# Seven-product weight blocks: one raw buffer shared by the weights and their sums, with a new block order

A Trainium2 kernel in Tile, reviewed for correctness before it was run.

## The reference

~~~python
import math
import jax, jax.numpy as jnp
from jax import lax
import numpy as np
D_MODEL = 2048
BATCH = 1
SEQ = 256
DEPTH = 2
HEAD_DIM = 128
SGU_GROUPS = 8
SGU_CHUNK = 128
SGU_WIDTH = SGU_GROUPS * HEAD_DIM
NSA_HEADS = 8
NSA_KV_GROUPS = 2
NSA_REP = NSA_HEADS // NSA_KV_GROUPS
NSA_WIDTH = NSA_HEADS * HEAD_DIM
KV_WIDTH = NSA_KV_GROUPS * HEAD_DIM
CMP_LEN = 32
CMP_STRIDE = 16
SLC_LEN = 64
SLC_TOP_N = 16
WINDOW = 512
Q_BLOCK = 128
N_BRANCH = 3
FORCE_SCORE = 1e9
EVEN_IN_WIDTH = 2 * SGU_WIDTH + NSA_WIDTH + 6 * KV_WIDTH + N_BRANCH * NSA_HEADS
EVEN_MIX_WIDTH = SGU_WIDTH + NSA_WIDTH
CONV_WIDTH = D_MODEL
CONV_K = 3
D_FF = -(-8 * D_MODEL // (3 * 256)) * 256
N_EVEN = (DEPTH + 1) // 2
N_ODD = DEPTH // 2
EPS = 1e-6
NEG = -1e30
kernel_name = 'hybrid_sgu_nsa_shortconv_trunk'
def rmsnorm(x, g):
    xf = x.astype(jnp.float32)
    y = xf * lax.rsqrt(jnp.mean(xf * xf, axis=-1, keepdims=True) + EPS)
    return (y * g.astype(jnp.float32)).astype(x.dtype)
def masked_softmax(s, mask):
    s = jnp.where(mask, s.astype(jnp.float32), NEG)
    m = jnp.max(s, axis=-1, keepdims=True)
    p = jnp.exp(s - m) * mask
    return p / jnp.maximum(jnp.sum(p, axis=-1, keepdims=True), 1e-30)
def alibi_slopes(n):
    return 2.0 ** (-8.0 * jnp.arange(1, n + 1, dtype=jnp.float32) / n)
def swiglu(h, w_gate, w_up, w_down):
    return (jax.nn.silu(h @ w_gate) * (h @ w_up)) @ w_down
def compress_blocks(kv, pe, w1, w2):
    b, s, g, d = kv.shape
    r = CMP_LEN // CMP_STRIDE
    n_cmp = s // CMP_STRIDE - (r - 1)
    chunks = kv.reshape(b, s // CMP_STRIDE, CMP_STRIDE, g, d)
    blocks = jnp.concatenate([chunks[:, j:j + n_cmp] for j in range(r)], axis=2)
    blocks = blocks + pe[None, None, :, None, :]
    hid = jax.nn.gelu(jnp.einsum('bnlgd,lde->bnge', blocks, w1))
    return jnp.einsum('bnge,ef->bngf', hid, w2)
def selection_importance(p_cmp, n_slc):
    r1 = SLC_LEN // CMP_STRIDE
    r2 = CMP_LEN // CMP_STRIDE
    n_cmp = p_cmp.shape[-1]
    pad = [(0, 0)] * (p_cmp.ndim - 1) + [(r2 - 1, r1 * n_slc - n_cmp)]
    pp = jnp.pad(p_cmp, pad)
    terms = []
    for m in range(r1):
        for n in range(r2):
            st = m - n + r2 - 1
            terms.append(pp[..., st: st + r1 * (n_slc - 1) + 1: r1])
    return jnp.sum(jnp.stack(terms, axis=0), axis=0)
def nsa_attention(q, k_cmp, v_cmp, k_slc, v_slc, k_win, v_win, gates):
    b, s, g, r, d = q.shape
    n_cmp = k_cmp.shape[1]
    n_slc = s // SLC_LEN
    top_n = min(SLC_TOP_N, n_slc)
    scale = d ** -0.5
    slopes = alibi_slopes(g * r).reshape(g, r)
    cmp_idx = jnp.arange(n_cmp)
    cmp_end = cmp_idx * CMP_STRIDE + CMP_LEN - 1
    cmp_mid = (cmp_idx * CMP_STRIDE).astype(jnp.float32) + (CMP_LEN - 1) / 2
    ks_blocks = k_slc.reshape(b, n_slc, SLC_LEN, g, d).transpose(0, 3, 1, 2, 4)
    vs_blocks = v_slc.reshape(b, n_slc, SLC_LEN, g, d).transpose(0, 3, 1, 2, 4)
    kw_pad = jnp.pad(k_win, ((0, 0), (WINDOW, 0), (0, 0), (0, 0)))
    vw_pad = jnp.pad(v_win, ((0, 0), (WINDOW, 0), (0, 0), (0, 0)))
    b_ix = jnp.arange(b)[:, None, None, None]
    g_ix = jnp.arange(g)[None, :, None, None]
    blk_ids = jnp.arange(n_slc)
    def one_block(qb):
        q0 = qb * Q_BLOCK
        t = q0 + jnp.arange(Q_BLOCK)
        tf = t.astype(jnp.float32)
        qblk = lax.dynamic_slice_in_dim(q, q0, Q_BLOCK, axis=1)
        gblk = lax.dynamic_slice_in_dim(gates, q0, Q_BLOCK, axis=1)
        s_c = jnp.einsum('bqgrd,bngd->bgrqn', qblk, k_cmp).astype(jnp.float32) * scale
        s_c = s_c - slopes[None, :, :, None, None] * (tf[:, None] - cmp_mid[None, :])
        p_c = masked_softmax(s_c, cmp_end[None, :] <= t[:, None])
        o_c = jnp.einsum('bgrqn,bngd->bqgrd', p_c.astype(v_cmp.dtype), v_cmp)
        imp = selection_importance(jnp.sum(p_c, axis=2), n_slc)
        cur = t // SLC_LEN
        causal = blk_ids[None, :] <= cur[:, None]
        forced = (blk_ids[None, :] == 0) | (blk_ids[None, :] == cur[:, None]) | (blk_ids[None, :] == cur[:, None] - 1)
        score = jnp.where(forced, FORCE_SCORE, jnp.where(causal, imp, -1.0))
        _, idx = lax.top_k(score, top_n)
        kg = ks_blocks[b_ix, g_ix, idx]
        vg = vs_blocks[b_ix, g_ix, idx]
        key_pos = idx[..., None] * SLC_LEN + jnp.arange(SLC_LEN)
        mask_s = key_pos <= t[None, None, :, None, None]
        dist = tf[None, None, :, None, None] - key_pos.astype(jnp.float32)
        s_s = jnp.einsum('bqgrd,bgqnld->bgrqnl', qblk, kg).astype(jnp.float32) * scale
        s_s = s_s - slopes[None, :, :, None, None, None] * dist[:, :, None]
        p_s = masked_softmax(s_s.reshape(b, g, r, Q_BLOCK, -1), mask_s.reshape(b, g, 1, Q_BLOCK, -1))
        o_s = jnp.einsum('bgrqnl,bgqnld->bqgrd', p_s.reshape(s_s.shape).astype(vg.dtype), vg)
        kw = lax.dynamic_slice_in_dim(kw_pad, q0, Q_BLOCK + WINDOW, axis=1)
        vw = lax.dynamic_slice_in_dim(vw_pad, q0, Q_BLOCK + WINDOW, axis=1)
        s_pos = q0 - WINDOW + jnp.arange(Q_BLOCK + WINDOW)
        rel = t[:, None] - s_pos[None, :]
        mask_w = (rel >= 0) & (rel < WINDOW) & (s_pos[None, :] >= 0)
        s_w = jnp.einsum('bqgrd,bkgd->bgrqk', qblk, kw).astype(jnp.float32) * scale
        s_w = s_w - slopes[None, :, :, None, None] * rel.astype(jnp.float32)
        p_w = masked_softmax(s_w, mask_w)
        o_w = jnp.einsum('bgrqk,bkgd->bqgrd', p_w.astype(vw.dtype), vw)
        return gblk[..., 0:1] * o_c + gblk[..., 1:2] * o_s + gblk[..., 2:3] * o_w
    out = lax.map(one_block, jnp.arange(s // Q_BLOCK))
    return out.transpose(1, 0, 2, 3, 4, 5).reshape(b, s, g * r * d)
def sgu_nsa_mixer(h, w_in, w_out, sgu_w, sgu_b, sgu_g,
                  cmp_pe_k, cmp_w1_k, cmp_w2_k, cmp_pe_v, cmp_w1_v, cmp_w2_v):
    b, s, _ = h.shape
    proj = h @ w_in
    sizes = [SGU_WIDTH, SGU_WIDTH, NSA_WIDTH] + [KV_WIDTH] * 6 + [N_BRANCH * NSA_HEADS]
    splits = np.cumsum(sizes)[:-1].tolist()
    u, v, q, kc, vc, ks, vs, kw, vw, gt = jnp.split(proj, splits, axis=-1)
    u = jax.nn.gelu(u)
    v = rmsnorm(jax.nn.gelu(v).reshape(b, s, SGU_GROUPS, HEAD_DIM), sgu_g)
    w_causal = sgu_w * jnp.tril(jnp.ones((SGU_CHUNK, SGU_CHUNK), sgu_w.dtype))
    v_ch = v.reshape(b, s // SGU_CHUNK, SGU_CHUNK, SGU_GROUPS, HEAD_DIM)
    s_gate = jnp.einsum('gtp,bnpgc->bntgc', w_causal, v_ch) + sgu_b.T[None, None, :, :, None]
    y_a = u * s_gate.reshape(b, s, SGU_WIDTH)
    kv_shape = lambda z: z.reshape(b, s, NSA_KV_GROUPS, HEAD_DIM)
    k_cmp = compress_blocks(kv_shape(kc), cmp_pe_k, cmp_w1_k, cmp_w2_k)
    v_cmp = compress_blocks(kv_shape(vc), cmp_pe_v, cmp_w1_v, cmp_w2_v)
    gates = jax.nn.sigmoid(gt.reshape(b, s, NSA_KV_GROUPS, NSA_REP, N_BRANCH))
    y_b = nsa_attention(q.reshape(b, s, NSA_KV_GROUPS, NSA_REP, HEAD_DIM), k_cmp, v_cmp,
                        kv_shape(ks), kv_shape(vs), kv_shape(kw), kv_shape(vw), gates)
    return jnp.concatenate([y_a, y_b], axis=-1) @ w_out
def short_conv_mixer(h, w_in, conv_w, w_out):
    bg, cg, z = jnp.split(h @ w_in, 3, axis=-1)
    z = cg * z
    zc = lax.conv_general_dilated(z, conv_w[:, None, :], window_strides=(1,),
                                  padding=[(CONV_K - 1, 0)],
                                  dimension_numbers=('NWC', 'WIO', 'NWC'),
                                  feature_group_count=CONV_WIDTH)
    return (bg * zc) @ w_out
def setup_inputs(seed: int = 0) -> dict:
    key = jax.random.key(seed)
    ks = jax.random.split(key, 24)
    nrm = lambda k, shape, fan_in: jax.random.normal(k, shape, jnp.float32) * fan_in ** -0.5
    gain = lambda k, shape: 1.0 + 0.1 * jax.random.normal(k, shape, jnp.float32)
    return {
        'x': jax.random.normal(ks[0], (BATCH, SEQ, D_MODEL), jnp.float32),
        'norm_mix': gain(ks[1], (DEPTH, D_MODEL)),
        'norm_ffn': gain(ks[2], (DEPTH, D_MODEL)),
        'norm_f': gain(ks[3], (D_MODEL,)),
        'w_in_ab': nrm(ks[4], (N_EVEN, D_MODEL, EVEN_IN_WIDTH), D_MODEL),
        'w_out_ab': nrm(ks[5], (N_EVEN, EVEN_MIX_WIDTH, D_MODEL), EVEN_MIX_WIDTH),
        'sgu_w': nrm(ks[6], (N_EVEN, SGU_GROUPS, SGU_CHUNK, SGU_CHUNK), SGU_CHUNK),
        'sgu_b': gain(ks[7], (N_EVEN, SGU_GROUPS, SGU_CHUNK)),
        'sgu_g': gain(ks[8], (N_EVEN, SGU_GROUPS, HEAD_DIM)),
        'cmp_pe_k': 0.1 * jax.random.normal(ks[9], (N_EVEN, CMP_LEN, HEAD_DIM), jnp.float32),
        'cmp_w1_k': nrm(ks[10], (N_EVEN, CMP_LEN, HEAD_DIM, HEAD_DIM), CMP_LEN * HEAD_DIM),
        'cmp_w2_k': nrm(ks[11], (N_EVEN, HEAD_DIM, HEAD_DIM), HEAD_DIM),
        'cmp_pe_v': 0.1 * jax.random.normal(ks[12], (N_EVEN, CMP_LEN, HEAD_DIM), jnp.float32),
        'cmp_w1_v': nrm(ks[13], (N_EVEN, CMP_LEN, HEAD_DIM, HEAD_DIM), CMP_LEN * HEAD_DIM),
        'cmp_w2_v': nrm(ks[14], (N_EVEN, HEAD_DIM, HEAD_DIM), HEAD_DIM),
        'w_in_c': nrm(ks[15], (N_ODD, D_MODEL, 3 * CONV_WIDTH), D_MODEL),
        'conv_w': nrm(ks[16], (N_ODD, CONV_K, CONV_WIDTH), CONV_K),
        'w_out_c': nrm(ks[17], (N_ODD, CONV_WIDTH, D_MODEL), CONV_WIDTH),
        'w_gate': nrm(ks[18], (DEPTH, D_MODEL, D_FF), D_MODEL),
        'w_up': nrm(ks[19], (DEPTH, D_MODEL, D_FF), D_MODEL),
        'w_down': nrm(ks[20], (DEPTH, D_FF, D_MODEL), D_FF),
    }
def reference(x, norm_mix, norm_ffn, norm_f, w_in_ab, w_out_ab, sgu_w, sgu_b, sgu_g,
              cmp_pe_k, cmp_w1_k, cmp_w2_k, cmp_pe_v, cmp_w1_v, cmp_w2_v,
              w_in_c, conv_w, w_out_c, w_gate, w_up, w_down):
    h = x
    for i in range(DEPTH):
        j = i // 2
        hn = rmsnorm(h, norm_mix[i])
        if i % 2 == 0:
            mix = sgu_nsa_mixer(hn, w_in_ab[j], w_out_ab[j], sgu_w[j], sgu_b[j], sgu_g[j],
                                cmp_pe_k[j], cmp_w1_k[j], cmp_w2_k[j],
                                cmp_pe_v[j], cmp_w1_v[j], cmp_w2_v[j])
        else:
            mix = short_conv_mixer(hn, w_in_c[j], conv_w[j], w_out_c[j])
        h = h + mix
        h = h + swiglu(rmsnorm(h, norm_ffn[i]), w_gate[i], w_up[i], w_down[i])
    return rmsnorm(h, norm_f)
_drawn_inputs = setup_inputs
def setup_inputs(seed=0):
    import zlib
    import numpy as np
    out = dict(_drawn_inputs(seed))
    spreads = {}
    factors = {'cmp_pe_k': 8.0}
    for name, (base, spread) in spreads.items():
        noise = np.random.default_rng([zlib.crc32(name.encode()), seed]).standard_normal(out[name].shape)
        drawn = base * np.exp(spread * noise) if base else spread * noise
        out[name] = __import__('jax').numpy.asarray(drawn.astype(out[name].dtype))
    for name, factor in factors.items():
        out[name] = (out[name] * factor).astype(out[name].dtype)
    return out
~~~

## The kernel before

This version passed the check below.

Parts that the change does not touch are left out, as marked.

~~~python
from contextlib import ExitStack
import concourse.bass as bass
import concourse.tile as tile
from concourse import mybir
from concourse.masks import make_identity
from concourse._compat import with_exitstack
F32 = mybir.dt.float32
BF16 = mybir.dt.bfloat16
F32R = mybir.dt.float32r
AF = mybir.ActivationFunctionType
ALU = mybir.AluOpType
AX = mybir.AxisListType
P = 128
S = 256
MT = 2
D = 2048
KT = D // P
DFF = 5632
FKT = DFF // P
NW = 512
EPS = 1e-6
HEADS = 8
GELU_A = 0.7978845608028654
GELU_B = 0.044715
NEG = -1e30
RAWS = 3
MORE = 1
SLOTS = 2
WIDE = 4
LATE_PAD = 32
PROBS, VALUES = 4, 6
PARTS = (4, 4, 3)
P1, P5, P6, P7 = FREE = (0, 4, 5, 6)
SUMS = {1: 0, 3: 1, 5: 2}
SUMS_LAST = {1: 0, 3: 1}
ORDER = "N0 N2 S1 N4 S3 S5 N6 N7"
ORDER_LAST = "N0 N2 S1 S3 N4 N5"
class Operand:
    def __init__(self, h=None, l=None):
        self.h, self.l, self.sh, self.sl = h, l, None, None
        self.sums, self.whole = {}, False
    def tile(self, kt, m):
        sl = slice(m * P, (m + 1) * P)
        return self.h[:, kt, sl], self.l[:, kt, sl]
    def places(self, kp):
        w = 4 if self.whole else 3
        return slice(w * self.sums[kp], w * self.sums[kp] + w)
    def sum(self, kp, i):
        if i == 3 and not self.whole:
            return self.tile(2 * kp, 1)
        j = self.places(kp).start + i
        return self.sh[:, j], self.sl[:, j]
class Ring:
    def __init__(self, make, n):
        self.make, self.tiles, self.at = make, [make() for _ in range(n)], 0
        self.users = [None] * (2 * n)
    def grow(self, tile):
        i = (self.at + 1) // 2
        self.tiles.insert(i, tile)
        self.users[2 * i:2 * i] = [None, None]
    def next(self, n):
        at = self.at
        if n > 2:
            at += at % 2
        return at % len(self.users), (n + 1) // 2
    def free(self, n, idle):
        at, k = self.next(n)
        return all(self.users[j] is None or idle(self.users[j]) for j in range(at, at + k))
    def take(self, n, user):
        at, k = self.next(n)
        self.users[at:at + k] = [user] * k
        self.at = (at + k) % len(self.users)
        return self.tiles[at // 2], 2 * (at % 2)
class Stream:
    def __init__(self, nc, raws, parts, psum):
        self.nc, self.psum = nc, psum
        self.raws = Ring(lambda: raws.tile([P, WIDE, NW], F32, name="raw", bufs=RAWS), RAWS)
        self.count = 0
        self.ring = Ring(lambda: self.parts(parts), SLOTS)
        self.wides, self.units = [], []
        self.loaded = self.split_to = self.done_to = 0
        self.soon = {}
        self.hooks = {}
        self.at_unit = 0
    def parts(self, pool):
        self.count += 1
        return tuple(pool.tile([P, WIDE, NW], F32R, name=f"w{x}{self.count}") for x in "hl")
    def bank(self, key):
        if key in FREE:
            return self.psum[1].tile([P, NW], F32, name="pm")
        return self.psum[0].tile([P, MT, NW], F32, name="pg")
    def widen(self, pool):
        self.ring.grow(self.parts(pool))
        for _ in range(MORE):
            self.raws.grow(pool.tile([P, WIDE, NW], F32, name="raw", bufs=MORE))
    def wide(self, n, load, units, **more):
        w = {"n": n, "load": load, "last": len(self.units) + len(units) - 1, "i": len(self.wides), **more}
        for u in units:
            u["wide"] = w
        self.wides.append(w)
        self.units.extend(units)
        return w
    def gemm(self, w, groups, n0, src, done, tail=0, between=None):
        chunk = {"ps": None, "done": done}
        first = len(self.units)
        for gi, (k0, gk) in enumerate(groups):
            ap = w[k0 * P:(k0 + gk) * P, n0:n0 + NW].rearrange("(k p) n -> p k n", p=P)
            self.wide(gk, lambda v, ap=ap: self.nc.sync.dma_start(out=v, in_=ap),
                      [{"k0": k, "o": k - k0, "src": src, "chunk": chunk} for k in range(k0, k0 + gk, 2)])
            if between and gi % 2 and gi < len(groups) - 1:
                ap, uses = between.pop(0)
                self.wide(WIDE, lambda v, ap=ap: self.nc.sync.dma_start(out=v.rearrange("p k n -> p (k n)").rearrange(
                    "p (l e) -> p l e", e=P), in_=ap), [{"use": use, "o": 2 * i} for i, use in enumerate(uses)])
        self.units[first]["first"] = True
        self.units[-1]["last"] = True
        if tail:
            self.units[-tail]["tail"] = tail
    def block(self, ws, order, src, begun, summed, done):
        nc = self.nc
        first = len(self.units)
        chunk = {"banks": {}, "uses": {}}
        def unit(o, *mms):
            u = {"o": o, "chunk": chunk, "mms": mms}
            for x, (_, _, key) in enumerate(mms):
                chunk["uses"].setdefault(key, []).append((id(u), x))
            return u
        for name in order.split():
            kp = int(name[1:])
            k0 = 2 * kp
            wk = [w[(kb + k0) * P:(kb + k0 + 2) * P, n0:n0 + NW].rearrange("(k p) n -> p k n", p=P) for w, kb, n0 in ws]
            def t(k, m, k0=k0):
                return lambda: src.tile(k0 + k, m)
            def s(i, kp=kp):
                return lambda: src.sum(kp, i)
            if name[0] == "N":
                def load(v, wk=wk):
                    for n in range(2):
                        nc.sync.dma_start(out=v[:, 2 * n:2 * n + 2], in_=wk[n])
                self.wide(4, load, [unit(2 * n, *[(k, t(k, m), (n, m)) for m in range(MT) for k in range(2)])
                                    for n in range(2)])
                continue
            raws = []
            def load1(v, wk=wk, raws=raws):
                raws.append(v)
                nc.sync.dma_start(out=v[:, 0:2], in_=wk[0])
                nc.sync.dma_start(out=v[:, 2], in_=wk[1][:, 1])
            def load2(v, wk=wk, raws=raws):
                raws.append(v)
                nc.sync.dma_start(out=v[:, 0], in_=wk[1][:, 1])
                nc.gpsimd.dma_start(out=v[:, 0], in_=wk[1][:, 0], accum_op=ALU.add)
            def sums(raws=raws):
                b, t = raws
                nc.vector.tensor_sub(t[:, 1], b[:, 0], t[:, 0])
                nc.vector.tensor_add(t[:, 2:4], b[:, 1:3], t[:, 1:2].to_broadcast([P, 2, NW]))
            self.wide(3, load1, [unit(0, (0, t(0, 0), P1), (1, t(1, 0), (0, 0)), (2, s(3), (1, 0)))], pre=sums)
            self.wide(4, load2, [unit(0, (0, s(0), P7), (1, s(2), P6)), unit(2, (0, t(1, 1), (0, 1)), (1, s(1), P5))])
            last_sum = len(self.units) - 1
        self.on(last_sum, lambda: summed(0, chunk["banks"]))
        self.on(last_sum + 1, lambda: summed(1, chunk["banks"]))
        end = len(self.units)
        self.soon[end - 2] = lambda: done(0, chunk["banks"])
        self.soon[end - 1] = lambda: done(1, chunk["banks"])
        for u, fn in begun:
            self.on(first + u, fn)
    def on(self, unit, fn, *args):
        self.hooks.setdefault(unit, []).append(lambda: fn(*args))
    def at(self, delay, fn):
        self.hooks.setdefault(self.at_unit + delay, []).append(fn)
    def load(self, most=None):
        while self.loaded < len(self.wides) and most != 0:
            w = self.wides[self.loaded]
            if not self.raws.free(w["n"], lambda x: x["i"] < self.split_to):
                return
            t, o = self.raws.take(w["n"], w)
            w["raw"] = t[:, o:o + w["n"]]
            w["load"](w["raw"])
            self.loaded += 1
            most = most and most - 1
    def split(self, pieces=None):
        w = self.wides[self.split_to]
        nc = self.nc
        n, src = w["n"], w["raw"]
        if "pre" in w:
            while self.loaded <= self.split_to + 1:
                before = self.loaded
                self.load()
                assert self.loaded > before
            w["pre"]()
        (h, l), o = self.ring.take(n, w)
        w["hv"], w["lv"] = h[:, o:o + n], l[:, o:o + n]
        for ks in pieces or (slice(0, n),):
            nc.scalar.activation(w["hv"][:, ks], src[:, ks], AF.Copy)
            nc.vector.tensor_sub(w["lv"][:, ks], src[:, ks], w["hv"][:, ks].bitcast(F32))
        self.split_to += 1
        self.load()
    def multiply(self, u, ms=range(MT)):
        nc = self.nc
        hv, lv = (u["wide"][x][:, u["o"]:] for x in ("hv", "lv"))
        c = u["chunk"]
        if "mms" in u:
            for x, (j, op, key) in enumerate(u["mms"]):
                uses = c["uses"][key]
                name = key if key in FREE else ("C", key[0])
                if name not in c["banks"]:
                    c["banks"][name] = self.bank(name)
                ps = c["banks"][name] if key in FREE else c["banks"][name][:, key[1]]
                first, last = uses[0] == (id(u), x), uses[-1] == (id(u), x)
                xh, xl = op()
                nc.tensor.matmul(ps, xh, hv[:, j, :], start=first, stop=False)
                nc.tensor.matmul(ps, xh, lv[:, j, :], start=False, stop=False)
                nc.tensor.matmul(ps, xl, hv[:, j, :], start=False, stop=last)
            return
        ps = c["ps"]
        for k in range(2):
            kt = u["k0"] + k
            for m in ms:
                xh, xl = u["src"].tile(kt, m)
                nc.tensor.matmul(ps[m], xh, hv[:, k, :], start=bool(u.get("first")) and k == 0, stop=False)
                nc.tensor.matmul(ps[m], xh, lv[:, k, :], start=False, stop=False)
                nc.tensor.matmul(ps[m], xl, hv[:, k, :], start=False, stop=bool(u.get("last")) and k == 1)
    def ahead(self, i):
        self.done_to = i
        while self.split_to < len(self.wides):
            w = self.wides[self.split_to]
            if w["last"] > i + 2 + i // 8 and i < 24 or not self.ring.free(w["n"], lambda x: x["last"] <= i):
                return
            self.split()
    def after(self, i):
        for fn in self.hooks.pop(i, []):
            fn()
    def run(self):
        n = len(self.units)
        i = 0
        while i < n:
            self.at_unit = i
            u = self.units[i]
            c = u.get("chunk")
            if c is None:
                w = u["wide"]
                u["use"](w["hv"][:, u["o"]:u["o"] + 2], w["lv"][:, u["o"]:u["o"] + 2])
                self.ahead(i)
                self.after(i)
                i += 1
                continue
            if u.get("first"):
                t = self.bank("C")
                c["ps"] = [t[:, m] for m in range(MT)]
            if u.get("tail"):
                tail = self.units[i:i + u["tail"]]
                while self.split_to <= tail[-1]["wide"]["i"]:
                    self.split()
                for m in range(MT):
# ... lines 253 to 255 left out
                i += u["tail"]
                continue
            self.multiply(u)
            if i in self.soon:
                self.soon[i]()
            self.ahead(i)
            if u.get("last"):
                c["done"](c["ps"])
            self.after(i)
            i += 1
        while self.hooks:
            self.at_unit = min(self.hooks)
            for fn in self.hooks.pop(self.at_unit):
                fn()
@with_exitstack
def trunk(ctx: ExitStack, tc: tile.TileContext, x, norm_mix, norm_ffn, norm_f, w_in_ab, w_out_ab, sgu_w, sgu_b,
# ... lines 272 to 275 left out
    const = ctx.enter_context(tc.tile_pool(name="const", bufs=1))
    raws = ctx.enter_context(tc.tile_pool(name="raws", bufs=RAWS))
    parts = ctx.enter_context(tc.tile_pool(name="parts", bufs=1))
    acts = ctx.enter_context(tc.tile_pool(name="acts", bufs=1))
    yp = ctx.enter_context(tc.tile_pool(name="yp", bufs=1))
    small = ctx.enter_context(tc.tile_pool(name="small", bufs=2))
    psg = ctx.enter_context(tc.tile_pool(name="psg", bufs=2, space=bass.MemoryType.PSUM))
    psm = ctx.enter_context(tc.tile_pool(name="psm", bufs=4, space=bass.MemoryType.PSUM))
    st = Stream(nc, raws, parts, (psg, psm))
    def bank():
        return st.bank(P1)
    h = acts.tile([P, MT, D], F32, name="h")
    a_h = acts.tile([P, KT, S], F32R, name="a_h")
    a_l = acts.tile([P, KT, S], F32R, name="a_l")
    row0 = const.tile([16, P], F32, name="row0")
# ... lines 291 to 293 left out
    ident = const.tile([P, P], F32, name="ident")
    make_identity(nc, ident)
    mhalf = const.tile([P, 8], F32, name="mhalf")
    nc.gpsimd.memset(mhalf, -0.5)
    def fold(n):
        t = const.tile([2 * n, n], F32, name=f"fold{n}")
        nc.gpsimd.memset(t, 0.0)
        for base in (0, -n):
            nc.gpsimd.affine_select(out=t, in_=t, compare_op=ALU.not_equal, fill=1.0, base=base, pattern=[[-1, n]],
                                    channel_multiplier=1)
        return t
    fold60, fold48 = fold(30), fold(24)
    gains = const.tile([P, 120], F32, name="gains")
    peT = const.tile([P, 64], F32, name="peT")
# ... lines 308 to 311 left out
    def rest_loads():
        t = tok.tile([P, MT, NW], F32, name="tk")
# ... lines 314 to 337 left out
    def split_T(banks, dst, kt0, gain):
        dh, dl = dst
        for b, t in enumerate(banks):
            k0 = kt0 + 2 * b
            if gain is None:
                nc.scalar.activation(dh[:, k0:k0 + 2, :], t, AF.Copy)
                nc.vector.tensor_sub(dl[:, k0:k0 + 2, :], t, dh[:, k0:k0 + 2, :].bitcast(F32))
            else:
                gs = [gain[:, k0 + k:k0 + k + 1] for k in range(2)]
                for k, g in enumerate(gs):
# ... lines 348 to 351 left out
    def square_sum(src, into):
        j = small.tile([P, NW], BF16, name="junk", bufs=1)
        nc.scalar.activation(j, src, AF.Square, accum_out=into)
    def rsqrt_mean(ss, n, width, name, r=None):
        v = small.tile([P, width], F32, name="v_" + name)
        nc.vector.tensor_scalar(v, ss, 1.0 / n, EPS, op0=ALU.mult, op1=ALU.add)
        if r is None:
            r = const.tile([P, width], F32, name="r_" + name)
        nc.gpsimd.tensor_tensor(r, v, mhalf[:, :width], op=ALU.pow)
        return r
    def row_scale(ssp, name, r=None):
        ss = small.tile([P, MT], F32, name="ss")
        nc.vector.tensor_reduce(ss, ssp, axis=AX.X, op=ALU.add)
        return rsqrt_mean(ss, D, MT, name, r)
    R = {}
    late = {}
    def x_split(src, dst, kp, gain=None):
        ks = slice(2 * kp, 2 * kp + 2)
        if kp not in dst.sums:
            split_T([src.rearrange("p (k m) c -> p k (m c)", k=2)], (dst.h, dst.l), 2 * kp, gain)
            return
        late.pop("parts", lambda: None)()
        xs = late["pool"].tile([P, 8, P], F32, name="xs")
        a = xs[:, :4]
        if gain is not None:
            for k in range(2):
                nc.scalar.activation(a[:, 2 * k:2 * k + 2], src[:, 2 * k:2 * k + 2], AF.Copy,
                                     scale=gain[:, 2 * kp + k:2 * kp + k + 1])
        elif src.space == bass.MemoryType.PSUM:
            nc.scalar.activation(a, src, AF.Copy)
        else:
            a = src
        to = dst.places(kp)
        n = to.stop - to.start
        nc.vector.tensor_sub(xs[:, 4:6], a[:, 0:2], a[:, 1:4:2])
        nc.vector.tensor_sub(xs[:, 6], a[:, 0], xs[:, 5])
        nc.vector.tensor_sub(xs[:, 7] if dst.whole else a[:, 1], a[:, 2], xs[:, 6])
        v = a.rearrange("p (k m) c -> p k (m c)", k=2)
        dh, dl, sh, sl = dst.h[:, ks], dst.l[:, ks], dst.sh[:, to], dst.sl[:, to]
# ... lines 391 to 395 left out
        late["parts"] = parts
        st.at(1, lambda: late.get("parts") is parts and late.pop("parts")())
    def x_pair(src, c, dst, kp, gain=None):
        t = transposed_bank(src, c).rearrange("p k (m c) -> p (k m) c", m=MT)
        st.at(1, lambda: x_split(t, dst, kp, gain))
    def open_late():
        next_region()
        pool = late["pool"] = region("late")
        pool.tile([P, LATE_PAD], F32, name="pad")
        for x, o in (("a", src_a), ("x", src_x)):
            o.sh, o.sl = (pool.tile([P, 3 * len(SUMS), P], F32R, name=f"s{x}_{y}") for y in "hl")
        src_a.sums = SUMS
        st.widen(pool)
    def second_operand(sums=None, whole=False):
        src_x.h, src_x.l = (yp.tile([P, KT, S], F32R, name=f"y{i}") for i in range(2))
        src_x.sums, src_x.whole = sums or {}, whole
    def summed(part, b):
        if part == 0:
            v = late["v"] = late["pool"].tile([P, 3, NW], F32, name="ga")
            late["g"], late["u"] = v[:, 1:], late["pool"].tile([P, MT, NW], F32, name="ub")
            nc.scalar.activation(v[:, 1], b[P1], AF.Copy, scale=-1.0)
            return
        v, u = late["v"], late["u"]
        nc.vector.tensor_add(v[:, 0], b[P6], v[:, 1])
        nc.vector.tensor_add(v[:, 2], b[P7], v[:, 0])
        nc.vector.tensor_add(u, b[P5][:, None, :].to_broadcast([P, MT, NW]), v[:, 0:3:2])
    R = {}
    def norm_from(name, gain):
        ssp = const.tile([P, MT, 4], F32, name="ssp_" + name)
        def squares(c, m):
            square_sum(h[:, m, c * NW:(c + 1) * NW], ssp[:, m, c:c + 1])
        def pair(kp):
            x_pair(h, kp * S, src_a, kp, gain)
        def scale():
            R[name] = row_scale(ssp, name)
        return squares, pair, scale
    def add_to_h(n2, squares=None):
        c0 = 2 * n2 * NW
        def sums(part, b):
            summed(part, b)
            if part:
# ... lines 437 to 439 left out
        def done(n, b):
            hs = h[:, :, c0 + n * NW:c0 + (n + 1) * NW]
            nc.vector.tensor_add(hs, b["C", n], hs)
            if squares:
                st.at(1, lambda: [squares(2 * n2 + n, m) for m in range(MT)])
        return sums, done
    stage = ExitStack()
    def region(name, bufs=1):
        return stage.enter_context(tc.tile_pool(name=name, bufs=bufs, reuse_waits="tile"))
# ... lines 449 to 454 left out
    ssx = const.tile([P, MT, 4], F32, name="ssp_x")
    r0, r0q, r0h = (const.tile([P, MT], F32, name=n) for n in ("r_x", "r0q", "r0h"))
# ... lines 457 to 464 left out
    NC = 15
    dist, cbias, cmask = [], [], []
    def masks():
        for qt in range(MT):
            n = (qt + 1) * P
            d = mix.tile([P, n], F32, name=f"dist{qt}")
            nc.gpsimd.iota(d, pattern=[[1, n]], base=-P * qt, channel_multiplier=-1, allow_small_or_imprecise_dtypes=True)
            nc.gpsimd.affine_select(out=d, in_=d, compare_op=ALU.is_ge, fill=NEG, base=P * qt, pattern=[[-1, n]],
                                    channel_multiplier=1)
            dist.append(d)
            d = mix.tile([P, NC], F32, name=f"cd{qt}")
            nc.gpsimd.iota(d, pattern=[[32, NC]], base=31 - 2 * P * qt, channel_multiplier=-2,
                           allow_small_or_imprecise_dtypes=True)
            b = mix.tile([P, HEADS, NC], F32, name=f"cb{qt}")
            for hd in range(HEADS):
                nc.gpsimd.tensor_scalar(b[:, hd, :], d, 0.5 * 2.0 ** -(hd + 1), 0.0, op0=ALU.mult, op1=ALU.add)
            nc.gpsimd.affine_select(out=b, in_=b, compare_op=ALU.is_ge, fill=NEG, base=P * qt - 31,
                                    pattern=[[0, HEADS], [-16, NC]], channel_multiplier=1)
            k = mix.tile([P, HEADS, NC], F32, name=f"cm{qt}")
            nc.gpsimd.memset(k, 1.0)
            nc.gpsimd.affine_select(out=k, in_=k, compare_op=ALU.is_ge, fill=0.0, base=P * qt - 31,
                                    pattern=[[0, HEADS], [-16, NC]], channel_multiplier=1)
            cbias.append(b)
            cmask.append(k)
    sw = mix.tile([P, 8, P], F32, name="sw")
    sg_b = mix.tile([P, 8 * P], F32, name="sg_b")
    w2 = mix.tile([P, 2, P], F32, name="w2")
    def mix_loads():
# ... lines 493 to 495 left out
        nc.scalar.dma_start(out=sg_b, in_=sgu_g[0].rearrange("g c -> (g c)").partition_broadcast(P))
        nc.gpsimd.affine_select(out=sw, in_=sw, compare_op=ALU.is_ge, fill=0.0, base=0, pattern=[[0, 8], [-1, P]],
                                channel_multiplier=1)
    src_a, src_x = Operand(a_h, a_l), Operand()
# ... lines 500 to 502 left out
    def to_tok(ps, scale, width=NW):
        t = tok.tile([P, MT, NW], F32, name="tk")
# ... lines 505 to 508 left out
    def done_cmp(ps):
        x_scale()
        t = []
        def later(i):
            w = tok.tile([P, MT * NW], F32, name="tk")[:, :64 * NC].rearrange("p (l g c) -> p l g c", l=32, g=2)
            v = transposed_bank(t[0], i * S).rearrange("p g (c l) -> p l g c", l=16)
            for j in range(2):
                pe = peT[:, i * 32 + 16 * j:i * 32 + 16 * j + 16]
                nc.vector.tensor_add(w[:, 16 * j:16 * j + 16], v[:, :, :, j:j + NC],
                                     pe[:, :, None, None].to_broadcast([P, 16, 2, NC]))
            xc[i] = yp.tile([P, 32, 2, 2 * NC], F32R, name=f"y{i}")
            w = w.rearrange("p l g c -> p l (g c)")
            nc.scalar.activation(xc[i][:, :, 0], w, AF.Copy)
            nc.vector.tensor_sub(xc[i][:, :, 1], w, xc[i][:, :, 0].bitcast(F32))
        st.at(1, lambda: t.append(to_tok(ps, r0)))
        st.at(2, lambda: later(0))
        st.at(3, lambda: later(1))
# ... lines 526 to 528 left out
    def cmp_part(i, q):
        def use(wh, wl):
            if q == 0:
                hid[i] = bank()
            for l in range(8):
                for w in (wh, wl):
                    nc.tensor.matmul(hid[i][:4 * NC, :P], xc[i][:, 8 * q + l].rearrange("p a c -> p (a c)"),
                                     w[:, l // 4, l % 4 * P:l % 4 * P + P], start=q == 0 and l == 0 and w is wh,
                                     stop=q == 3 and l == 7 and w is wl)
            if q == 3:
                v = att.tile([P, 2 * S], F32, name="s")[:4 * NC, :P]
# ... lines 540 to 542 left out
    def cmp_gelu(i, hv):
        t = bank()[:, :2 * NC]
        nc.tensor.matmul(t, hv, fold60, start=True, stop=True)
        v = small.tile([P, 2 * NC], F32, name="hw")
        nc.vector.tensor_copy(v, t)
        q = small.tile([P, 2 * NC], F32, name="hq")
        nc.vector.tensor_mul(q, v, v)
        nc.vector.tensor_scalar(q, q, GELU_B, 1.0, op0=ALU.mult, op1=ALU.add)
        nc.vector.tensor_mul(q, q, v)
        st.at(1, lambda: cmp_tanh(i, q, v))
# ... lines 553 to 555 left out
    def cmp_act(i, q, v):
        nc.vector.tensor_scalar(q, q, 0.5, 0.5, op0=ALU.mult, op1=ALU.add)
        if i == 0:
            hid[i] = mix.tile([P, 2 * NC], F32, name="hgk")
            nc.vector.tensor_mul(hid[i], q, v)
        else:
            q, v = (t.rearrange("p (g c) -> p g c", g=2)[:, :, None, :].to_broadcast([P, 2, 4, NC]) for t in (q, v))
            nc.vector.tensor_mul(hgv[:, :, :, :NC], q, v)
        st.at(1, cmp_out_k if i == 0 else cmp_out_v)
    def cmp_out_k():
        t = bank()
        nc.tensor.matmul(t[:, :2 * NC], w2[:, 0], hid[0], start=True, stop=True)
        kc = mix.tile([P, 2, NC], F32, name="kc")
        nc.vector.tensor_copy(kc, t[:, :2 * NC].rearrange("p (g c) -> p g c", g=2))
        kv["kc"] = kc
    hgv = mix.tile([P, 2, 4, 32], F32, name="hgv")
    csp = [mix.tile([P, 4, 32], F32, name=f"cs{i}") for i in range(2)]
    pcT = mix.tile([P, 4, P], F32, name="pcT")
    for t in (hgv, *csp, pcT):
        nc.gpsimd.memset(t, 0.0)
    def cmp_out_v():
        t = bank()
        for g in range(2):
            nc.tensor.matmul(t[:, g * P:(g + 1) * P], hgv[:, g].rearrange("p r n -> p (r n)"), w2[:, 1], start=True,
                             stop=True)
        vc = mix.tile([P, 2, P], F32, name="vc")
        nc.vector.tensor_copy(vc, t[:, :2 * P].rearrange("p (g c) -> p g c", g=2))
        kv["vc"] = vc
    kT = mix.tile([P, 2, 2, S], F32, name="kT")
    def done_kv(br):
        def done(ps):
            t = tok.tile([P, MT, NW], F32, name="tk")
            kv[br] = mix.tile([P, MT, S], F32, name=f"kv{br}")
# ... lines 589 to 599 left out
    gate = mix.tile([P, MT, 24], F32, name="gate")
    wg = []
    def gate_load():
        wg.append(xv.tile([P, 4 * S], F32, name="xv")[:, :KT * 24].rearrange("p (k n) -> p k n", n=24))
        nc.gpsimd.dma_start(out=wg[0], in_=win[:, 4608:4632].rearrange("(k p) n -> p k n", p=P))
    def gate_split():
        t = xv.tile([P, 4 * S], F32R, name="xv")[:, :KT * 48].rearrange("p (k a n) -> p k a n", a=2, n=24)
        nc.scalar.activation(t[:, :, 0], wg[0], AF.Copy)
        nc.vector.tensor_sub(t[:, :, 1], wg[0], t[:, :, 0].bitcast(F32))
        wg.append(t)
    def gate_part(q):
        if q == 0:
            wg.append(bank())
        for kt in range(4 * q, 4 * q + 4):
            for xs in (a_h, a_l):
                nc.tensor.matmul(wg[2][:48, :S], wg[1][:, kt].rearrange("p a n -> p (a n)"), xs[:, kt],
                                 start=kt == 0 and xs is a_h, stop=kt == KT - 1 and xs is a_l)
        if q == 3:
            t = att.tile([P, 2 * S], F32, name="s")[:48, :S]
            nc.vector.tensor_copy(t, wg[2][:48, :S])
            st.at(1, lambda: gate_out(t))
    def gate_out(t):
        b = bank()
        for m in range(MT):
            nc.tensor.matmul(b[:, m * 24:m * 24 + 24], t[:, m * P:(m + 1) * P], fold48, start=True, stop=True)
        for m in range(MT):
            nc.scalar.activation(gate[:, m], b[:, m * 24:m * 24 + 24], AF.Tanh, scale=r0h[:, m:m + 1])
        nc.vector.tensor_scalar(gate, gate, 0.5, 0.5, op0=ALU.mult, op1=ALU.add)
    qT = mix.tile([P, HEADS, S], F32, name="qT")
    def done_q(g):
# ... lines 630 to 638 left out
    def scores(hd, qt):
        g, n = hd // 4, (qt + 1) * P
        t = bank()
        sv = t[:, :2 * n].rearrange("p (b n) -> p b n", n=n)
        nc.tensor.matmul(sv, qT[:, hd, qt * P:(qt + 1) * P], kT[:, g, :, :n], start=True, stop=True)
        s = att.tile([P, 2, S], F32, name="s")
        for b in range(2):
            nc.vector.scalar_tensor_tensor(s[:, b, :n], dist[qt], 2.0 ** -(hd + 1), sv[:, b], op0=ALU.mult, op1=ALU.add)
        mx = small.tile([P, 2], F32, name="mx")
        nc.vector.tensor_reduce(mx, s[:, :, :n], axis=AX.X, op=ALU.max, negate=True)
        st.at(1, lambda: exponents(hd, qt, s, mx))
    def exponents(hd, qt, s, mx):
        n = (qt + 1) * P
        sm = small.tile([P, 2], F32, name="sm")
# ... lines 653 to 655 left out
    def weigh(hd, qt, s, sm):
        n = (qt + 1) * P
        cf = small.tile([P, 2], F32, name="cf")
# ... lines 659 to 663 left out
    def probs_T(hd, qt):
        g, nb = hd // 4, qt + 1
        if hd % 4 == 0:
            pT[g, qt] = att.tile([P, 2, nb, 4, P], F32, name=f"pT{qt}", bufs=1)
        s = prob.pop((hd, qt))
        t = bank()
        tv = t[:, :2 * nb * P].rearrange("p (b k q) -> p b k q", b=2, k=nb)
# ... lines 671 to 674 left out
    def compressed(g, qt):
        t = bank()
        sv = t[:, :4 * 16].rearrange("p (h n) -> p h n", n=16)[:, :, :NC]
        for r in range(4):
            nc.tensor.matmul(sv[:, r], qT[:, 4 * g + r, qt * P:(qt + 1) * P], kv["kc"][:, g], start=True, stop=True)
        s = csp[(2 * g + qt) % 2][:, :, :NC]
        nc.vector.tensor_add(s, sv, cbias[qt][:, 4 * g:4 * g + 4])
        mx = small.tile([P, 4], F32, name="cmx")
        nc.vector.tensor_reduce(mx, s, axis=AX.X, op=ALU.max)
        nc.vector.tensor_sub(s, s, mx[:, :, None].to_broadcast([P, 4, NC]))
        st.at(1, lambda: exp_compressed(g, qt, s))
    def exp_compressed(g, qt, s):
        nc.scalar.activation(s, s, AF.Exp)
        st.at(1, lambda: weigh_compressed(g, qt, s))
    def weigh_compressed(g, qt, s):
        nc.vector.tensor_mul(s, s, cmask[qt][:, 4 * g:4 * g + 4])
        sm = small.tile([P, 4], F32, name="csm")
        nc.vector.tensor_reduce(sm, s, axis=AX.X, op=ALU.add)
        nc.vector.tensor_scalar_max(sm, sm, 1e-30)
        nc.vector.reciprocal(sm, sm)
        gv = gate[:, qt, 12 * g:12 * g + 12].rearrange("p (h b) -> p h b", b=3)
        nc.vector.tensor_mul(sm, sm, gv[:, :, 0])
        nc.vector.tensor_mul(s, s, sm[:, :, None].to_broadcast([P, 4, NC]))
    def compressed_T(g, qt):
        t = bank()
# ... lines 700 to 703 left out
    def values(g, qt):
        o = bank()
        p, first = pT.pop((g, qt)), True
        if src_x.h is None:
            second_operand()
        y_h, y_l = src_x.h, src_x.l
        for b in range(2):
            for k in range(qt + 1):
                nc.tensor.matmul(o, kv[b][:, k, g * P:(g + 1) * P],
                                 p[:, b, k].rearrange("p h q -> p (h q)"), start=first, stop=False)
                first = False
        nc.tensor.matmul(o, kv["vc"][:, g], pcT.rearrange("p r q -> p (r q)"), start=False, stop=True)
        ov = o.rearrange("p (h q) -> p h q", q=P)
        hs, qs = slice(8 + 4 * g, 12 + 4 * g), slice(qt * P, (qt + 1) * P)
        nc.scalar.activation(y_h[:, hs, qs], ov, AF.Copy)
        nc.vector.tensor_sub(y_l[:, hs, qs], ov, y_h[:, hs, qs].bitcast(F32))
    def attention(first, step):
        for g in range(2):
            for qt in range(MT):
                u = first + step * (8 * g + 4 * qt)
                st.hooks.setdefault(u + 1, []).append(lambda g=g, qt=qt: compressed(g, qt))
                st.hooks.setdefault(u + 5, []).append(lambda g=g, qt=qt: compressed_T(g, qt))
                for r in range(4):
                    st.hooks.setdefault(u + step * r, []).append(lambda hd=4 * g + r, qt=qt: scores(hd, qt))
                    st.hooks.setdefault(u + step * r + PROBS, []).append(lambda hd=4 * g + r, qt=qt: probs_T(hd, qt))
                st.hooks.setdefault(u + step * 3 + VALUES, []).append(lambda g=g, qt=qt: values(g, qt))
    vg = {}
    wT = sw
# ... lines 732 to 737 left out
    ssv = const.tile([P, MT, 8], F32, name="ssv")
    rv = const.tile([P, MT, 8], F32, name="rv")
    def done_v(c):
        gs = slice(4 * c, 4 * c + 4)
        def done(ps):
            vg[c] = xv.tile([P, 4 * S], F32, name="xv").rearrange("p (m c) -> p m c", m=MT)
# ... lines 744 to 746 left out
        def squares():
            j = tok.tile([P, MT, NW], F32, name="tk")
            nc.scalar.activation(j, vg[c], AF.Square)
            st.at(1, lambda: norm(j))
        def norm(j):
            nc.vector.tensor_reduce(ssv[:, :, gs], j.rearrange("p m (g c) -> p m g c", c=P), axis=AX.X, op=ALU.add)
            v = small.tile([P, MT, 4], F32, name="v_v")
            nc.vector.tensor_scalar(v, ssv[:, :, gs], 1.0 / P, EPS, op0=ALU.mult, op1=ALU.add)
            nc.gpsimd.tensor_tensor(rv[:, :, gs], v, mhalf.rearrange("p (m c) -> p m c", m=MT), op=ALU.pow)
            for k in range(4):
                st.at(1 + k, lambda k=k: scale(k))
# ... lines 758 to 764 left out
    def done_u(c):
        sp = []
        def spatial():
            for b in range(2):
                t = bank()
                for k in range(2):
                    g = 4 * c + 2 * b + k
                    kk = 2 * b + k
                    nc.tensor.matmul(t[:, k * S:(k + 1) * S], wT[:, g], vg[c][:, :, kk * P:(kk + 1) * P], start=True,
                                     stop=True)
                sp.append(t)
        def done(ps):
            t = tok.tile([P, MT, NW], F32, name="tk")
# ... lines 778 to 878 left out
    def open_conv():
        cv["p"] = top.enter_context(tc.tile_pool(name="convt", bufs=2, reuse_waits="tile"))
        r2 = cv["r2"] = const.tile([P, MT], F32, name="r2")
        nc.vector.tensor_mul(r2, R["c1"], R["c1"])
    def done_cz(c):
# ... lines 884 to 896 left out
        def conv(b):
            if b == 0:
                cv[c] = cv["p"].tile([P, 4, S], F32, name="zc")
# ... lines 900 to 947 left out
    ssf = const.tile([P, MT, 4], F32, name="ssp_o")
    ov = out[0].rearrange("(m p) d -> p m d", p=P)
    def load_gain(c):
        nf[c] = nf["p"].tile([P, NW], F32, name="nfg")
# ... lines 952 to 964 left out
    def last(c):
        def add(m, ps):
            hs = h[:, m, c * NW:(c + 1) * NW]
            nc.vector.tensor_add(hs, ps, hs)
# ... lines 969 to 977 left out
        def done_tail(m, ps):
            add(m, ps)
            v = small.tile([P, 1], F32, name="nf_v")
            nc.vector.scalar_tensor_tensor(v, ssf[:, m, 3:4], 1.0 / D, nf_ss[:, m:m + 1], op0=ALU.mult, op1=ALU.add)
            r = small.tile([P, 1], F32, name="nf_r")
# ... lines 983 to 993 left out
    nf_ss = const.tile([P, MT], F32, name="nf_ss")
# ... lines 995 to 1003 left out
    one = small.tile([P, 1], F32, name="one")
# ... lines 1005 to 1026 left out
_INS = ['x', 'norm_mix', 'norm_ffn', 'norm_f', 'w_in_ab', 'w_out_ab', 'sgu_w', 'sgu_b', 'sgu_g', 'cmp_pe_k', 'cmp_w1_k',
        'cmp_w2_k', 'cmp_pe_v', 'cmp_w1_v', 'cmp_w2_v', 'w_in_c', 'conv_w', 'w_out_c', 'w_gate', 'w_up', 'w_down']
_OUTS = [((1, 256, 2048), 'float32')]
def kernel(**inputs):
# ... lines 1031 to 1037 left out
    for name in _INS:
        a = _np.ascontiguousarray(inputs[name])
        arrays[f"in_{name}_dram"] = a
        args.append(nc.dram_tensor(f"in_{name}_dram", a.shape, _mybir.dt.from_np(a.dtype), kind="ExternalInput").ap())
    for i, (shape, dtype) in enumerate(_OUTS):
        dt = _mybir.dt.from_np(_np.dtype(dtype))
        args.append(nc.dram_tensor(f"out_{i}_dram", shape, dt, kind="ExternalOutput").ap())
# ... lines 1045 to 1050 left out
~~~

## The change

Each seven-product pair of k-tiles now loads its weights into one four-slot raw tile (stage A) and splits them. The tile is then overwritten in place with the derived weight sums, which are split as stage B, so a pair no longer needs two raw tiles. Except for the last pair of each order, other work is placed between A and B in `ORDER` and `ORDER_LAST` so that the in-place sums have time to finish. Raw tiles carry an explicit `free` flag, and `FORM` chooses whether the first sum comes from an accumulating DMA or from the vector engine.

~~~diff
--- before.py
+++ after.py
@@ -32,10 +32,11 @@
 PARTS = (4, 4, 3)
 P1, P5, P6, P7 = FREE = (0, 4, 5, 6)
 SUMS = {1: 0, 3: 1, 5: 2}
 SUMS_LAST = {1: 0, 3: 1}
-ORDER = "N0 N2 S1 N4 S3 S5 N6 N7"
-ORDER_LAST = "N0 N2 S1 S3 N4 N5"
+ORDER = "N0 N2 A1 N4 B1 A3 N6 B3 A5 B5 N7"
+FORM = "dma"
+ORDER_LAST = "N0 N2 A1 N4 B1 A3 B3 N5"
 class Operand:
     def __init__(self, h=None, l=None):
         self.h, self.l, self.sh, self.sl = h, l, None, None
         self.sums, self.whole = {}, False
@@ -123,39 +124,46 @@
             u = {"o": o, "chunk": chunk, "mms": mms}
             for x, (_, _, key) in enumerate(mms):
                 chunk["uses"].setdefault(key, []).append((id(u), x))
             return u
+        raws = {}
         for name in order.split():
-            kp = int(name[1:])
+            kind, kp = name[0], int(name[1:])
             k0 = 2 * kp
             wk = [w[(kb + k0) * P:(kb + k0 + 2) * P, n0:n0 + NW].rearrange("(k p) n -> p k n", p=P) for w, kb, n0 in ws]
             def t(k, m, k0=k0):
                 return lambda: src.tile(k0 + k, m)
             def s(i, kp=kp):
                 return lambda: src.sum(kp, i)
-            if name[0] == "N":
+            if kind == "N":
                 def load(v, wk=wk):
                     for n in range(2):
                         nc.sync.dma_start(out=v[:, 2 * n:2 * n + 2], in_=wk[n])
                 self.wide(4, load, [unit(2 * n, *[(k, t(k, m), (n, m)) for m in range(MT) for k in range(2)])
                                     for n in range(2)])
-                continue
-            raws = []
-            def load1(v, wk=wk, raws=raws):
-                raws.append(v)
-                nc.sync.dma_start(out=v[:, 0:2], in_=wk[0])
-                nc.sync.dma_start(out=v[:, 2], in_=wk[1][:, 1])
-            def load2(v, wk=wk, raws=raws):
-                raws.append(v)
-                nc.sync.dma_start(out=v[:, 0], in_=wk[1][:, 1])
-                nc.gpsimd.dma_start(out=v[:, 0], in_=wk[1][:, 0], accum_op=ALU.add)
-            def sums(raws=raws):
-                b, t = raws
-                nc.vector.tensor_sub(t[:, 1], b[:, 0], t[:, 0])
-                nc.vector.tensor_add(t[:, 2:4], b[:, 1:3], t[:, 1:2].to_broadcast([P, 2, NW]))
-            self.wide(3, load1, [unit(0, (0, t(0, 0), P1), (1, t(1, 0), (0, 0)), (2, s(3), (1, 0)))], pre=sums)
-            self.wide(4, load2, [unit(0, (0, s(0), P7), (1, s(2), P6)), unit(2, (0, t(1, 1), (0, 1)), (1, s(1), P5))])
-            last_sum = len(self.units) - 1
+            elif kind == "A":
+                def load(v, wk=wk, form=FORM):
+                    nc.sync.dma_start(out=v[:, 0:2], in_=wk[0])
+                    nc.sync.dma_start(out=v[:, 2], in_=wk[1][:, 1])
+                    if form == "dma":
+                        nc.sync.dma_start(out=v[:, 3], in_=wk[1][:, 1])
+                        nc.gpsimd.dma_start(out=v[:, 3], in_=wk[1][:, 0], accum_op=ALU.add)
+                    else:
+                        nc.sync.dma_start(out=v[:, 3], in_=wk[1][:, 0])
+                def pre(w, form=FORM):
+                    if form != "dma":
+                        v = w["raw"]
+                        nc.vector.tensor_add(v[:, 3], v[:, 3], v[:, 2])
+                def post(w):
+                    v = w["raw"]
+                    nc.vector.tensor_sub(v[:, 0], v[:, 0], v[:, 3])
+                    nc.vector.tensor_add(v[:, 1:3], v[:, 1:3], v[:, 0:1].to_broadcast([P, 2, NW]))
+                raws[kp] = self.wide(4, load, [unit(0, (0, t(0, 0), P1), (1, t(1, 0), (0, 0))),
+                                               unit(2, (0, s(3), (1, 0)), (1, s(0), P7))], pre=pre, post=post)
+            else:
+                self.wide(3, None, [unit(0, (0, s(2), P6), (1, t(1, 1), (0, 1)), (2, s(1), P5))], of=raws.pop(kp))
+                last_sum = len(self.units) - 1
+        assert not raws
         self.on(last_sum, lambda: summed(0, chunk["banks"]))
         self.on(last_sum + 1, lambda: summed(1, chunk["banks"]))
         end = len(self.units)
         self.soon[end - 2] = lambda: done(0, chunk["banks"])
@@ -168,30 +176,34 @@
         self.hooks.setdefault(self.at_unit + delay, []).append(fn)
     def load(self, most=None):
         while self.loaded < len(self.wides) and most != 0:
             w = self.wides[self.loaded]
-            if not self.raws.free(w["n"], lambda x: x["i"] < self.split_to):
-                return
-            t, o = self.raws.take(w["n"], w)
-            w["raw"] = t[:, o:o + w["n"]]
-            w["load"](w["raw"])
+            if w["load"] is None:
+                w["raw"] = w["of"]["raw"]
+            else:
+                if not self.raws.free(w["n"], lambda x: x["free"]):
+                    return
+                t, o = self.raws.take(w["n"], w)
+                w["raw"] = t[:, o:o + w["n"]]
+                w["free"] = False
+                w["load"](w["raw"])
+                most = most and most - 1
             self.loaded += 1
-            most = most and most - 1
     def split(self, pieces=None):
         w = self.wides[self.split_to]
         nc = self.nc
         n, src = w["n"], w["raw"]
         if "pre" in w:
-            while self.loaded <= self.split_to + 1:
-                before = self.loaded
-                self.load()
-                assert self.loaded > before
-            w["pre"]()
+            w["pre"](w)
         (h, l), o = self.ring.take(n, w)
         w["hv"], w["lv"] = h[:, o:o + n], l[:, o:o + n]
         for ks in pieces or (slice(0, n),):
             nc.scalar.activation(w["hv"][:, ks], src[:, ks], AF.Copy)
             nc.vector.tensor_sub(w["lv"][:, ks], src[:, ks], w["hv"][:, ks].bitcast(F32))
+        if "post" in w:
+            w["post"](w)
+        else:
+            w.get("of", w)["free"] = True
         self.split_to += 1
         self.load()
     def multiply(self, u, ms=range(MT)):
         nc = self.nc
@@ -221,9 +233,9 @@
     def ahead(self, i):
         self.done_to = i
         while self.split_to < len(self.wides):
             w = self.wides[self.split_to]
-            if w["last"] > i + 2 + i // 8 and i < 24 or not self.ring.free(w["n"], lambda x: x["last"] <= i):
+            if w["last"] > i + 2 + i // 8 and i < 24 or self.loaded <= self.split_to or not self.ring.free(w["n"], lambda x: x["last"] <= i):
                 return
             self.split()
     def after(self, i):
         for fn in self.hooks.pop(i, []):
~~~

## The check

The check is the build for the chip, then a run in the instruction-level simulator with its race detector on. The run must end, and the outputs must be finite and agree with the reference within bounds. The ways it can end:

A. it passes
B. a data race: two accesses to the same memory (SBUF, PSUM or DRAM) that nothing orders, a PSUM bank conflict among them
C. a semaphore race: a wait that different increments can meet, or an increment or clear that is not ordered with a wait and can change what the wait sees
D. deadlock or hang: instructions wait on each other for ever, whether the build finds the cycle, the simulator stops, or the run times out
E. NaN or inf turns up in an output or on the way
F. wrong values: finite, but they differ from the reference by more than the check allows
G. a read of memory that was never written or still holds another tile's data, or an access out of bounds
H. the build refuses the kernel: no space, an operand or instruction that the hardware rules do not allow, or a check of the builder such as low-precision accumulation
I. the chip stops the program with an error

## The review, before the run

**Algebra of A and B: safe.** The old code used t0=W1k0+W1k1, t1=b0−t0, t2=b1+t1 and t3=b2+t1. A loads b0, b1, b2 and t0 into slots 0..3. `post` writes t1, t2, t3 over slots 0..2. Operand pairing is unchanged: `unit(2, (0, s(3), (1, 0)), (1, s(0), P7))` uses slots 2 and 3, and B pairs t1 with s(2), t2 with t(1,1), t3 with s(1).

**In-place update: safe.** `post` is emitted after A's Copy and `tensor_sub` have read the raw tile, and B's split comes later. All of these are tile accesses that Tile orders. The accumulating DMA into `v[:, 3]` follows the plain load of the same bytes, as before.

**Raw ring: safe.** The takers are N0 N2 A1 N4 A3 N6 A5 N7, on three tiles, or four after `widen`.
- With three tiles, A1's tile is next wanted by N6, after B1. A3's is wanted by N7, after B3. A5's is wanted in the next block, after B5.
- B needs no tile, so the `self.loaded <= self.split_to` return should not leave a unit without `hv`.
- Every taker gets `free` at load and is released by its own split or by its B.

**Parts ring and start/stop flags: safe.** A and B each take one whole parts tile. `uses` is filled in unit order, so first and last stay right.

**Unit counts.** A block still has 19 units (14 for `ORDER_LAST`), so `begun` offsets keep their range. N6 moves from unit 15 to 11, and in the last order N4 moves from 10 to 6. The operand pairs must be ready by then. The four P banks already forced those transposes to the start of the block, so this is probably fine. P5..P7 are now held until unit 17. That narrows slack without forming an evident cycle.

**Least trusted: hooks at the end of a block.** `summed(0)` is hooked on `last_sum` and `summed(1)` on `last_sum + 1`. `done(0)` is in `soon[end - 2]` and `done(1)` in `soon[end - 1]`.

- Old order: S5 ended at unit 14, then N6 (15, 16) and N7 (17, 18). `summed(1)` ran after 15 and `done(0)` at 17.
- New order: N0 0–1, N2 2–3, A1 4–5, N4 6–7, B1 8, A3 9–10, N6 11–12, B3 13, A5 14–15, B5 16, N7 17–18. So `last_sum` is 16, `summed(1)` hangs on 17, and `end - 2` is also 17.
- `run` calls `self.soon[i]()` straight after `multiply`, and `self.after(i)` only after `ahead`. So `done(0)` is now traced before `summed(1)`.
- `ORDER_LAST` does the same: B3 is 11, N5 is 12–13, and both land on 12.

For `add_to_h` this looks harmless. Its `done` only adds the C bank into `h`, and the squares come a unit later. The gate/up and conv consumers are out of view, but `summed` publishes `late["g"]` as `v[:, 1:]` for the n=0 output. A `done(0)` that combines `b["C", 0]` with `late["g"]` needs both rows.

At that moment `v[:, 1]` (−P1) has been written by `summed(0)`. `v[:, 2]` is written only by `nc.vector.tensor_add(v[:, 2], b[P7], v[:, 0])` in `summed(1)`. `v` is a fresh "ga" tile each block, so the read touches bytes this tile never wrote. They lie in a region reused from earlier tiles, or in the previous block's "ga". Tile orders accesses as traced, so it would make the write wait for the read and would not repair the order. The simulator would refuse the read.

The change passes only if every such `done(0)` leaves `late["g"]` to a later hook. That is unlikely, because `soon` exists to drain the bank at once.

**Numerics.** The products and sums are the same; only accumulation order differs.

Chances: A 23%, B 1%, C 1%, D 5%, E 13%, F 8%, G 46%, H 2%, I 1%.

Forecast: G

## The result

The version read memory that it had not written, or went out of bounds.

~~~text
RuntimeError: Attempt to read data for sbuf tensor ga_3097 (id: 194) accessed memory that's potentially conflicting with
  - pT1_2033 (line 679, id: 161)
~~~

## The repair

A later version passed the same check. Against the failing version:

~~~diff
--- before.py
+++ after.py
@@ -153,24 +153,25 @@
                     if form != "dma":
                         v = w["raw"]
                         nc.vector.tensor_add(v[:, 3], v[:, 3], v[:, 2])
                 def post(w):
                     v = w["raw"]
                     nc.vector.tensor_sub(v[:, 0], v[:, 0], v[:, 3])
                     nc.vector.tensor_add(v[:, 1:3], v[:, 1:3], v[:, 0:1].to_broadcast([P, 2, NW]))
                 raws[kp] = self.wide(4, load, [unit(0, (0, t(0, 0), P1), (1, t(1, 0), (0, 0))),
                                                unit(2, (0, s(3), (1, 0)), (1, s(0), P7))], pre=pre, post=post)
+                first_sum = len(self.units) - 2
             else:
                 self.wide(3, None, [unit(0, (0, s(2), P6), (1, t(1, 1), (0, 1)), (2, s(1), P5))], of=raws.pop(kp))
                 last_sum = len(self.units) - 1
         assert not raws
-        self.on(last_sum, lambda: summed(0, chunk["banks"]))
-        self.on(last_sum + 1, lambda: summed(1, chunk["banks"]))
+        self.soon[first_sum] = lambda: summed(0, chunk["banks"])
+        self.soon[last_sum] = lambda: summed(1, chunk["banks"])
         end = len(self.units)
         self.soon[end - 2] = lambda: done(0, chunk["banks"])
         self.soon[end - 1] = lambda: done(1, chunk["banks"])
         for u, fn in begun:
             self.on(first + u, fn)
     def on(self, unit, fn, *args):
         self.hooks.setdefault(unit, []).append(lambda: fn(*args))
     def at(self, delay, fn):
         self.hooks.setdefault(self.at_unit + delay, []).append(fn)
~~~

## Which parts matter

Each of these was run through the same check:

- only the part of the repair at lines 162 to 162 (from `else:`) of the failing version: read memory that it had not written, or went out of bounds, as before

## Why

**The fault.** The change shortened the tail of each block but left the callbacks at their old offsets. The failing lines are `self.on(last_sum, lambda: summed(0, chunk["banks"]))` and `self.on(last_sum + 1, lambda: summed(1, chunk["banks"]))`. They stand against the unchanged `self.soon[end - 2] = lambda: done(0, chunk["banks"])`.

**The counts, within one block.**

- Old `ORDER`: N0 0–1, N2 2–3, S1 4–6, N4 7–8, S3 9–11, S5 12–14, N6 15–16, N7 17–18. `last_sum` is 14, `summed(1)` hangs on 15, `done(0)` on 17.
- New `ORDER`: N0 0–1, N2 2–3, A1 4–5, N4 6–7, B1 8, A3 9–10, N6 11–12, B3 13, A5 14–15, B5 16, N7 17–18. `last_sum` is 16, so `summed(1)` and `done(0)` both hang on 17.
- `ORDER_LAST`: before, `summed(1)` hung on 10 and `done(0)` on 12. Now B3 is unit 11, and both hang on 12.

Within one unit, `run` calls `self.soon[i]()` right after `multiply`. It calls `self.after(i)` only after `ahead`. So `done(0)` is emitted before `summed(1)`.

**How the message arises.** `summed(0)` makes a new `ga` tile and writes only its row 1, through `nc.scalar.activation(v[:, 1], b[P1], AF.Copy, scale=-1.0)`. It also publishes `late["g"]` as `v[:, 1:]`. Rows 0 and 2 are written in `summed(1)`, by the adds into `v[:, 0]` and `v[:, 2]`.

A `done(0)` that reads `late["g"]` therefore reads row 2 before anything has written it. Those bytes still belong to `pT1`, an attention tile whose memory the late region reuses. That fits the refusal printed: a read for `ga_3097` that conflicts with `pT1_2033`. Tile orders accesses to the same memory in the order the code emits them, so it cannot move the later write ahead of this read.

**What the repair does.** `self.soon[last_sum] = lambda: summed(1, chunk["banks"])` emits the combination right after B5's products (B3's in the last order). That is one unit before `done(0)`, and it removes the read of an unwritten row.

The move of `summed(0)` goes with it. Left in `on(last_sum)`, it would run after `soon[last_sum]`, so `summed(1)` would use a missing or earlier `late["v"]`. `first_sum` is the first unit of the last A, 14 in `ORDER` and 9 in `ORDER_LAST`. P1 gets its last product there, since only an A's first unit feeds P1. P7 ends at the next unit, and P5 and P6 at `last_sum`, so all inputs are complete when used. The four `soon` keys in a block are distinct, so none overwrites another.

The line `first_sum = len(self.units) - 2` alone failed as before, as it must: nothing reads it until the two hook lines change. The cure lies in those two lines, and `first_sum` only serves them. It is a real cure, because the rows are written before they are read.

Hooking both calls on `last_sum` with `on`, in that order, should also put the writes first (not run).

**Not settled.** The reading instruction is in lines left out; no use of `late["g"]` is printed. The message does not name the row or say which order string the block used. The two hook lines were not run separately. The new raw-buffer scheme, in-place sums and order strings are untouched by the repair, and the repaired version passed.

## On a chip

Yes, it would do harm: going by the code, `done(0)` would combine with `late["g"]` before `summed(1)` has done its adds, and the output would be silently wrong. The emitted order makes the later write wait for the read, so timing would not hide it. No chip run is shown.

## The review in hindsight

The forecast was right. The deciding step was numbering the units of the new order strings and finding that "`last_sum` is 16, `summed(1)` hangs on 17, and `end - 2` is also 17". The review then checked in `run` that `soon` is called before `after`. From there it separated the row of `ga` that `summed(0)` writes from the rows that only `summed(1)` writes. It also saw that dependency tracking would preserve the bad order instead of mending it.

It inferred the reader from the shape of `late["g"]` and said that the consumers were out of view. The tool's naming of `ga` agrees with that inference. Its findings that the raw ring, the in-place update and the unit pairing were safe are consistent with the repaired version, which keeps them all and passes.

## What to carry to other kernels

When a schedule string or the number of units per stage changes, number the units again and check every callback whose position is an offset from a stage or from the end. If two callbacks now land on the same unit, read the driver loop to see which list runs first. When a tile is filled in two steps, each reader must be emitted after the writes of every part it reads, because the framework keeps the emitted order of accesses to the same bytes and will not swap a late write in front of an early read.
